# A change to a kernel

A Trainium2 kernel in Tile for eight cores. Each change is traced through the code before it is run; then its result is given, and at the end why.

## The inputs

From the reference program:

~~~python
D_MODEL = 1024
BATCH = 1
SEQ = 1024
DEPTH = 2
N_A_LAYERS = DEPTH // 2
N_B_LAYERS = DEPTH - N_A_LAYERS
RET_HEADS = 4
RET_QK_DIM = D_MODEL // RET_HEADS
RET_V_DIM = 2 * RET_QK_DIM
RET_CHUNK = 128
DIFF_HEAD_DIM = 64
DIFF_HEADS = D_MODEL // (2 * DIFF_HEAD_DIM)
Q_BLOCK = 128
D_FF = ((8 * D_MODEL // 3 + 127) // 128) * 128
CONV_WIDTH = 3
ROPE_BASE = 10000.0
EPS = 1e-6
kernel_name = "yoco_retention_diffattn_convffn"
_drawn_inputs = setup_float32
def setup_float32(seed: int = 0) -> dict:
    key = jax.random.key(0)
    ks = jax.random.split(key, 24)
    D, F = D_MODEL, D_FF
    ret_in = 2 * RET_HEADS * RET_QK_DIM + 2 * RET_HEADS * RET_V_DIM
    ret_v = RET_HEADS * RET_V_DIM
    diff_w = DIFF_HEADS * 2 * DIFF_HEAD_DIM
    def w(k, shape, fan_in):
        return jax.random.normal(k, shape, jnp.float32) * (fan_in ** -0.5)
    def gain(k, shape):
        return 1.0 + 0.02 * jax.random.normal(k, shape, jnp.float32)
    return {
        "x": jax.random.normal(ks[0], (BATCH, SEQ, D), jnp.float32),
        "a_norm_pre": gain(ks[1], (N_A_LAYERS, D)),
        "a_norm_post": gain(ks[2], (N_A_LAYERS, D)),
        "a_w_in": w(ks[3], (N_A_LAYERS, D, ret_in), D),
        "a_w_out": w(ks[4], (N_A_LAYERS, ret_v, D), ret_v),
        "kv_norm": gain(ks[5], (D,)),
        "w_kv": w(ks[6], (D, 2 * diff_w), D),
        "b_norm_pre": gain(ks[7], (N_B_LAYERS, D)),
        "b_norm_post": gain(ks[8], (N_B_LAYERS, D)),
        "b_w_q": w(ks[9], (N_B_LAYERS, D, diff_w), D),
        "b_lambda": 0.1 * jax.random.normal(ks[10], (N_B_LAYERS, 4, DIFF_HEAD_DIM), jnp.float32),
        "b_subln": gain(ks[11], (N_B_LAYERS, 2 * DIFF_HEAD_DIM)),
        "b_w_out": w(ks[12], (N_B_LAYERS, diff_w, D), diff_w),
        "ffn_norm_pre": gain(ks[13], (DEPTH, D)),
        "ffn_norm_post": gain(ks[14], (DEPTH, D)),
        "ffn_w_up": w(ks[15], (DEPTH, D, 2 * F), D),
        "ffn_conv_w": w(ks[16], (DEPTH, CONV_WIDTH, 2 * F), CONV_WIDTH),
        "ffn_conv_b": 0.02 * jax.random.normal(ks[17], (DEPTH, 2 * F), jnp.float32),
        "ffn_w_down": w(ks[18], (DEPTH, F, D), F),
    }
def setup_float32(seed=0):
    import zlib
    import numpy as np
    out = dict(_drawn_inputs(seed))
    spreads = {}
    factors = {'kv_norm': 3.107,
     'b_norm_pre': 4.824,
     'b_norm_post': 17.367,
     'b_subln': 13.553,
     'ffn_norm_post': 3.043}
    for name, (base, spread) in spreads.items():
        noise = np.random.default_rng([zlib.crc32(name.encode()), seed]).standard_normal(out[name].shape)
        drawn = base * np.exp(spread * noise) if base else spread * noise
        out[name] = __import__('jax').numpy.asarray(drawn.astype(out[name].dtype))
    for name, factor in factors.items():
        out[name] = (out[name] * factor).astype(out[name].dtype)
    return out
def setup_inputs():
    return {k: jnp.asarray(v).astype(jnp.bfloat16) for k, v in setup_float32(0).items()}
~~~

## The kernel

This version passes the check below.

~~~python
import math
import numpy as np
from concourse import bass, mybir
BF = mybir.dt.bfloat16
H16 = mybir.dt.float16
F32 = mybir.dt.float32
I32 = mybir.dt.int32
ET = mybir.EngineType
AF = mybir.ActivationFunctionType
OP = mybir.AluOpType
AX = mybir.AxisListType
GROUPS = [list(range(8))]
D = 1024
S = 1024
C = 256
NC = 4
TK = 32
FF = 2816
FL = 352
EPS = 1e-6
FT = [(0, 128), (128, 128), (256, 96)]
def input_shard_spec():
    all8 = ("core_a", "core_b", "hbm")
    return {
        "a_w_out": (None, all8, None),
        "b_w_q": (None, None, all8),
        "b_w_out": (None, all8, None),
        "ffn_w_down": (None, all8, None),
    }
def _f16(a):
    return np.ascontiguousarray(a.astype(np.float16))
def _bf16(a):
    import ml_dtypes
    return np.ascontiguousarray(a.astype(ml_dtypes.bfloat16))
def _decay_tables():
    h = np.arange(4, dtype=np.float64)
    lg = np.log1p(-np.power(2.0, -5.0 - h))
    j = np.arange(128)[:, None]
    d = np.arange(1024)[None, :]
    rel = d - j
    out = np.zeros((8, 128, 1024))
    for r in range(8):
        out[r] = np.where(rel >= 0, np.exp(lg[r // 2] * np.maximum(rel, 0)), 0.0) / 16.0
    two = np.zeros((8, 128, 2, 896))
    two[:, :, 0, :], two[:, :, 1, :] = out[:, :, :896], out[:, :, 128:]
    return _f16(two)
def _rope_tables():
    half = 128
    inv = 1.0 / (10000.0 ** np.linspace(0.0, 1.0, half))
    ang = inv[:, None] * np.arange(S)[None, :]
    return _f16(np.stack([np.cos(ang), np.sin(ang)], axis=1))
class Plan:
    HOP = 120.0
    TICK = 3413.3
    BUSY = 3060.0
    def __init__(self):
        self.t = {"pe": 0.0, "act": 0.0, "dve": 0.0, "pool": 0.0}
        self.w = {}
        self.last = {}
        self.cols = {}
        self.bank = {}
    def pe_time(self, start, cols, rows):
        k = int(start // self.TICK)
        a, b = (self.cols.get(k - i, 0.0) >= self.BUSY for i in (1, 2))
        dur = max(27.0, cols * ((0.513 if b else 0.417) if a else 0.833))
        k = int((start + dur) // self.TICK)
        self.cols[k] = self.cols.get(k, 0.0) + cols * rows / 128.0
        return dur
    @staticmethod
    def span(ap):
        row = ap.ap[0][0]
        es = mybir.dt.size(ap.dtype)
        lo = ap.offset % row if row else ap.offset
        hi = lo + sum((n - 1) * abs(st) for st, n in list(ap.ap)[1:]) + 1
        return ap.tensor.name, lo * es, hi * es
    def rdy(self, ap):
        name, lo, hi = self.span(ap)
        return max([e for a, b, e, _ in self.w.get(name, ()) if a < hi and lo < b], default=0.0)
    def put(self, ap, end, eng=None):
        name, lo, hi = self.span(ap)
        self.w[name] = [x for x in self.w.get(name, ()) if x[0] < lo or x[1] > hi] + [(lo, hi, end, eng)]
    def op(self, eng, out, ins, dur):
        start = max([self.t[eng]] + [self.rdy(a) for a in ins])
        start = max(start, self.rdy(out) - self.HOP)
        banks = [a.tensor.name for a in ins if str(a.space) == "PSUM"]
        for b in banks:
            if self.bank.get(b, (eng,))[0] != eng:
                start = max(start, self.bank[b][1] + self.HOP)
        if eng == "pe":
            dur = self.pe_time(start, *dur)
        for a in ins + [out]:
            self.last[a.tensor.name] = max(self.last.get(a.tensor.name, 0.0), start + dur)
        for b in banks:
            self.bank[b] = (eng, start + dur)
        self.t[eng] = start + dur
        self.put(out, start + dur + self.HOP, eng)
def _n(ap):
    n = 1
    for d in ap.shape[1:]:
        n *= d
    return n
class Eng:
    def __init__(self, plan, eng, real):
        self.plan, self.eng, self.real = plan, eng, real
    def __getattr__(self, name):
        fn = getattr(self.real, name)
        def call(*args, **kw):
            inst = fn(*args, **kw)
            is_ap = lambda v: hasattr(v, "tensor") and hasattr(v, "offset")
            aps = [v for v in list(args) + list(kw.values()) if is_ap(v)]
            out = kw.get("out", args[0] if args else None)
            ins = [a for a in aps if a is not out]
            if self.eng == "pe":
                dur = (_n(out), args[1].shape[0])
            elif self.eng == "act":
                dur = 55 + 0.833 * max(_n(a) for a in ins[:1]) + 93.0 * sum(1 for k in ("scale", "bias") if is_ap(kw.get(k)))
                if "accum_out" in kw:
                    dur += 125
                    ins = [a for a in ins if a is not kw["accum_out"]]
            elif self.eng == "pool":
                dur = 100 + 2.2 * _n(out)
            else:
                n = max(_n(a) for a in aps if _n(a)) if name != "tensor_reduce" else _n(ins[0])
                two = all(mybir.dt.size(a.dtype) == 2 and str(a.space) != "PSUM" for a in aps if _n(a) > 1)
                if name in ("tensor_copy", "tensor_scalar", "memset"):
                    psum = any(str(a.space) == "PSUM" for a in aps)
                    dur = 70 + n * (0.26 if two else (1.04 if psum else 0.52)) + 60.0 * sum(1 for k in ("scalar1", "scalar2") if is_ap(kw.get(k)))
                elif name == "tensor_tensor":
                    dur = 70 + n * (0.52 if two else 1.04)
                else:
                    dur = 70 + n * 1.04
            self.plan.op(self.eng, out, ins, dur)
            if "accum_out" in kw:
                self.plan.put(kw["accum_out"], self.plan.t[self.eng] + Plan.HOP)
            return inst
        return call
def kernel(tc, ins, outs):
    nc = tc.nc
    out = outs[0]
    dec_d = nc.inline_tensor(_decay_tables(), name="dec_tab")
    rope_d = nc.inline_tensor(_rope_tables(), name="rope_tab")
    ident_np = np.eye(128)
    mneg_np = np.where(np.arange(128)[None, :] <= np.arange(128)[:, None], 0.0, -1e38)
    eps_hi = float(_bf16(np.array([EPS]))[0])
    eps_np = np.zeros((128, 128))
    eps_np[0], eps_np[1] = eps_hi, EPS - eps_hi
    one = np.ones((128, 128))
    cst_d = nc.inline_tensor(_bf16(np.stack([ident_np, mneg_np, one / D, one / 512, eps_np, one], axis=1)), name="cst_tab")
    csth_d = nc.inline_tensor(_f16(ident_np), name="csth_tab")
    plan = Plan()
    T, A, V, G = Eng(plan, "pe", nc.tensor), Eng(plan, "act", nc.scalar), Eng(plan, "dve", nc.vector), Eng(plan, "pool", nc.gpsimd)
    lam_init = 0.8 - 0.6 * math.exp(-0.3)
    with (
        tc.sbuf_pool(name="w", bufs=1) as W,
        tc.sbuf_pool(name="xt", bufs=1) as XT,
        tc.sbuf_pool(name="rv", bufs=2) as RV,
        tc.sbuf_pool(name="wk", bufs=2) as K2,
        tc.sbuf_pool(name="k3", bufs=3) as K3,
        tc.sbuf_pool(name="k4", bufs=4) as K4,
        tc.sbuf_pool(name="k1", bufs=1) as K1,
        tc.sbuf_pool(name="sm", bufs=2) as SM,
        tc.sbuf_pool(name="s6", bufs=6) as S6,
        tc.psum_pool(name="ps", bufs=4) as PS,
        tc.psum_pool(name="sc", bufs=2) as SC,
        tc.manual_schedule(engines={ET.PE, ET.Activation, ET.DVE, ET.SP}),
    ):
        pid = nc.sync.partition_id()
        slots1, slots2 = [None] * 4, [None] * 2
        def turn(tile, slots):
            old = slots.pop(0)
            slots.append(tile.tensor.name)
            if old is not None:
                plan.put(tile[:], plan.last.get(old, 0.0) + Plan.HOP)
            return tile
        def sc_next():
            return slots2[0]
        def ps(shape=(128, 2, 256), dt=F32):
            return turn(PS.tile(list(shape), dt, name="pst", tag="pst"), slots1)
        def ps2(shape=(128, 2, 512), dt=F32):
            return turn(SC.tile(list(shape), dt, name="sct", tag="sct"), slots2)
        xin = K3.tile([128, 1024], BF, name="xin", tag="act")
        nc.sync.dma_start(out=xin[:], in_=ins["x"][0].rearrange("(c t) d -> c t d", c=NC)[:, bass.ds(pid * TK, TK), :])
        plan.put(xin[:], 6000.0)
        cst = W.tile([128, 6, 128], BF, name="cst")
        nc.scalar.dma_start(out=cst[:], in_=cst_d[:, :, :])
        identb = cst[:, 0, :]
        mean_d, mean_v = cst[:, 2, :], cst[:, 3, :]
        mneg = cst[:, 1, :]
        gains = W.tile([74, 128], BF, name="gains")
        gpre = W.tile([8, 128], BF, name="gpre")
        nc.scalar.dma_start(out=gpre[:], in_=ins["a_norm_pre"][0, :].rearrange("(t p) -> t p", p=128))
        lamt = W.tile([128, 4, 64], BF, name="lamt")
        gnames = [("a_norm_pre", 0), ("a_norm_post", 0), ("kv_norm", None), ("b_norm_pre", 0), ("b_norm_post", 0),
                  ("ffn_norm_pre", 0), ("ffn_norm_pre", 1), ("ffn_norm_post", 0), ("ffn_norm_post", 1)]
        def load_small():
            nc.sync.dma_start(out=lamt[:], in_=ins["b_lambda"][0].rearrange("a b -> (a b)").partition_broadcast(128).rearrange("p (a b) -> p a b", a=4))
            for i, (n, l) in enumerate(gnames):
                if n in ("ffn_norm_pre", "ffn_norm_post"):
                    continue
                src = ins[n][:] if l is None else ins[n][l, :]
                nc.sync.dma_start(out=gains[i * 8:(i + 1) * 8, :], in_=src.rearrange("(t p) -> t p", p=128))
            for i, n in ((5, "ffn_norm_pre"), (7, "ffn_norm_post")):
                nc.sync.dma_start(out=gains[i * 8:(i + 2) * 8, :], in_=ins[n].rearrange("l (t p) -> (l t) p", p=128))
            nc.sync.dma_start(out=gains[72:73, :], in_=ins["b_subln"][0:1, :])
            nc.sync.dma_start(out=gains[73:74, :], in_=ins["b_subln"][0:1, :])
        win = W.tile([128, 8, 1024], BF, name="win", tag="win")
        wv = ins["a_w_in"][0].rearrange("(t p) f -> p t f", p=128)
        hd = pid // 2
        nc.sync.dma_start(out=win[:, :, 0:256], in_=wv[:, :, bass.ds(hd * 256, 256)])
        nc.sync.dma_start(out=win[:, :, 256:512], in_=wv[:, :, bass.ds(hd * 256 + 1024, 256)])
        csth = W.tile([128, 128], H16, name="csth")
        nc.sync.dma_start(out=csth[:], in_=csth_d[:, :])
        ident = csth[:]
        rope = W.tile([128, 2, 1024], H16, name="rope", tag="rope")
        dec = W.tile([128, 2, 896], H16, name="dec")
        wao = W.tile([128, 2, 1024], BF, name="wao")
        apid = nc.scalar.partition_id()
        def load_p1():
            nc.scalar.dma_start(out=rope[:], in_=rope_d[:, :, :])
            nc.scalar.dma_start(out=win[:, :, 512:768], in_=wv[:, :, bass.ds(apid * 256 + 2048, 256)])
            nc.scalar.dma_start(out=win[:, :, 768:1024], in_=wv[:, :, bass.ds(apid * 256 + 4096, 256)])
            nc.scalar.dma_start(out=dec[:], in_=dec_d[bass.ds(apid, 1), :, :, :].rearrange("a p u f -> (a p) u f"))
            nc.scalar.dma_start(out=wao[:], in_=ins["a_w_out"][0].rearrange("(t p) f -> p t f", p=128))
        cwr = W.tile([16, FL], BF, name="cwr")
        for l in range(2):
            for j in range(4):
                src = ins["ffn_conv_w"][l, j, :] if j < 3 else ins["ffn_conv_b"][l, :]
                src = src.rearrange("(u f) -> u f", u=2)
                nc.sync.dma_start(out=cwr[l * 8 + j * 2:l * 8 + j * 2 + 2, :], in_=src[:, bass.ds(pid * FL, FL)])
        wup = [W.tile([128, 8, 2, FL], BF, name="wup0", tag="wup0"), None]
        wdn = [W.tile([128, 3, 1024], BF, name=f"wdn{l}") for l in range(2)]
        wqkv = W.tile([128, 8, 384], BF, name="wqkv")
        wbo = W.tile([128, 1024], BF, name="wbo")
        def load_up(l, q=nc.sync, us=(0, 1)):
            wu = ins["ffn_w_up"][l].rearrange("(t p) f -> p t f", p=128)
            for u in us:
                q.dma_start(out=wup[l][:, :, u, :], in_=wu[:, :, bass.ds((pid if q is nc.sync else apid) * FL + u * FF, FL)])
        def load_down(l, q=nc.sync):
            wd = ins["ffn_w_down"][l]
            q.dma_start(out=wdn[l][:, 0:2, :], in_=wd[0:256, :].rearrange("(t p) f -> p t f", p=128))
            q.dma_start(out=wdn[l][0:96, 2, :], in_=wd[256:352, :])
        load_small()
        wkv = ins["w_kv"][:, :].rearrange("(t p) f -> p t f", p=128)
        def load_qkv(i):
            src = ins["b_w_q"][0].rearrange("(t p) f -> p t f", p=128) if i == 0 else wkv[:, :, bass.ds(apid * 128 + (i - 1) * 1024, 128)]
            nc.scalar.dma_start(out=wqkv[:, :, i * 128:(i + 1) * 128], in_=src)
        def rsqrt(dst, v, p, n):
            k = 0.375 ** 0.2
            pool = K2 if n >= 128 else S6
            y = pool.tile([128, n], F32, name="nry", tag=f"nry{n}")
            V.tensor_scalar(out=y[:p].bitcast(I32), in0=v.bitcast(I32), scalar1=-0.5, scalar2=1594948968.0, op0=OP.mult, op1=OP.add)
            yield plan.rdy(y[:p])
            t = pool.tile([128, n], F32, name="nrt", tag=f"nrt{n}")
            V.tensor_tensor(out=t[:p], in0=y[:p], in1=v, op=OP.mult)
            yield plan.rdy(t[:p])
            V.tensor_tensor(out=t[:p], in0=t[:p], in1=y[:p], op=OP.mult)
            yield plan.rdy(t[:p])
            V.scalar_tensor_tensor(out=t[:p], in0=t[:p], scalar=-10.0 / 3.0 * k * k, in1=t[:p], op0=OP.add, op1=OP.mult)
            yield plan.rdy(t[:p])
            V.scalar_tensor_tensor(out=dst, in0=t[:p], scalar=5.0 * k ** 4, in1=y[:p], op0=OP.add, op1=OP.mult)
            yield plan.rdy(dst)
        def evac(dst, src):
            A.copy(out=dst, in_=src)
        g0 = W.tile([128, 8], F32, name="g0")
        xres = [W.tile([128, 8, TK], F32, name=f"xres{c}") for c in range(NC)]
        gp = ps([128, 8], BF)
        T.transpose(gp[:], gpre[:, :], identb[0:8, 0:8])
        V.tensor_copy(out=g0[:], in_=gp[:])
        xp = ps2([128, 8, 128], BF)
        for f in range(8):
            T.transpose(xp[:, f, :], xin[:, f * 128:(f + 1) * 128], identb)
        for c in range(NC):
            A.copy(out=xres[c][:], in_=xp[:, :, c * TK:(c + 1) * TK])
        gT = W.tile([128, 74], F32, name="gT")
        gTh = W.tile([128, 74], H16, name="gTh")
        def gbc(t, gi):
            return t[:, gi * 8:(gi + 1) * 8].unsqueeze(2).to_broadcast([128, 8, TK])
        def setup_gains():
            gp = ps([128, 80], BF)
            T.transpose(gp[:, 0:74], gains[:, :], identb[0:74, 0:74])
            V.tensor_copy(out=gT[:], in_=gp[:, 0:74])
            V.tensor_copy(out=gTh[:], in_=gT[:])
        def allgather(dst, src, c):
            with tc.collective(replica_groups=GROUPS, shared_outs=[dst[:]], sems=1, stream=f"s{c}") as cc:
                inc = cc.remote_dma_broadcast_einops(dst[:], src[:], remote_sem=cc.sems[0], repeat="R p f -> S p R f")
                cc.wait_inc(cc.sems[0], inc, acquire=[dst[:]])
            plan.put(dst[:], plan.rdy(src[:]) + 3600)
        def alltoall(dst, src, c):
            with tc.collective(replica_groups=GROUPS, shared_outs=[dst[:]], sems=1, stream=f"s{c}") as cc:
                inc = cc.remote_dma_broadcast_einops(dst[:], src[:], remote_sem=cc.sems[0], rearrange="R p S f -> S p R f")
                cc.wait_inc(cc.sems[0], inc, acquire=[dst[:]])
            plan.put(dst[:], plan.rdy(src[:]) + 3600)
        xT_tiles = {}
        def ag_x(c, src):
            dst = XT.tile([128, 8, C], H16, name=f"xT{c}", tag=f"xT{c}")
            allgather(dst, src, c)
            xT_tiles[c] = dst
            return dst[:].rearrange("p r (f t) -> p r f t", f=8)
        def scale_qkv():
            for t in range(8):
                for lo, hi, gi in ((0, 128, 3), (128, 384, 2)):
                    w = wqkv[:, t, lo:hi]
                    V.tensor_scalar(out=w.bitcast(H16), in0=w, scalar1=gT[:, gi * 8 + t:gi * 8 + t + 1], scalar2=None, op0=OP.mult)
                yield plan.t["dve"] + 2000
        cvT = W.tile([128, 3, 16], F32, name="cvT")
        nlam = W.tile([128, 1], F32, name="nlam")
        subg = W.tile([128, 1], F32, name="subg")
        def setup_late():
            cvp = ps([128, 3, 16], BF)
            for i, (o, n) in enumerate(FT):
                T.transpose(cvp[:n, i, :], cwr[:, o:o + n], identb[0:16, 0:16])
            for i, (o, n) in enumerate(FT):
                V.tensor_copy(out=cvT[:n, i, :], in_=cvp[:n, i, :])
        def setup_lambda():
            lp = SM.tile([128, 2, 64], F32, name="lp")
            lv = lamt[:].rearrange("p (a b) e -> p a b e", b=2)
            V.tensor_tensor(out=lp[:], in0=lv[:, :, 0, :], in1=lv[:, :, 1, :], op=OP.mult)
            ls = SM.tile([128, 2], F32, name="ls")
            V.tensor_reduce(out=ls[:], in_=lp[:], axis=AX.X, op=OP.add)
            le = SM.tile([128, 2], F32, name="le")
            A.activation(out=le[:], in_=ls[:], func=AF.Exp)
            V.tensor_tensor(out=nlam[:], in0=le[:, 1:2], in1=le[:, 0:1], op=OP.subtract)
            V.tensor_scalar(out=nlam[:], in0=nlam[:], scalar1=-lam_init, scalar2=None, op0=OP.add)
            V.tensor_scalar(out=subg[:], in0=gT[:, 72:73], scalar1=1.0 - lam_init, scalar2=None, op0=OP.mult)
        kvv = W.tile([128, 4, 1024], H16, name="kvv", tag="kvv")
        kT = kvv[:, 0:2, :]
        vv = kvv[:, 2:4, :].rearrange("p a (b e) -> p (a b) e", e=256)
        def proj_fm(dst_ps, wt, x):
            for f in range(8):
                T.matmul(dst_ps, wt(f), x[:, :, f, :], start=(f == 0), stop=(f == 7))
                if f == 3:
                    yield plan.t["pe"]
        def tokens_flat(x):
            xv = K2.tile([128, 8, C], H16, name="xv", tag="T8")
            for h in range(2):
                fs = slice(h * 4, h * 4 + 4)
                V.tensor_copy(out=xv[:, fs, :].rearrange("p f (r t) -> p r f t", t=TK), in_=x[:, :, fs, :])
            return xv
        aux = {}
        def spawn(key, gen):
            aux[key] = [plan.t["pe"], gen]
            advance(aux, key)
        def settle(*keys):
            while any(k in aux for k in keys):
                catch_up(min(aux[k][0] for k in keys if k in aux))
        def out_proj(msg, lhs, rhs, ni, wait=()):
            tiles = {}
            early = 2 if ni > 1 else 0
            def part(pr, idx):
                if pr not in tiles:
                    tiles[pr] = ps2()[:, :, 0:C] if pr < early else ps()[:]
                for u in range(2):
                    for i in idx:
                        T.matmul(tiles[pr][:, u, :], lhs(i, pr * 2 + u), rhs(i), start=(i == 0), stop=(i == ni - 1))
            def out(pr):
                evac(msg[:, :, pr * 2:pr * 2 + 2, :], tiles[pr].rearrange("p f (s t) -> p s f t", s=8))
            for pr in range(early):
                part(pr, range(ni - 1))
                yield plan.t["pe"]
            if wait:
                yield "gap", lambda: None if any(k in aux for k in wait) else plan.rdy(rhs(ni - 1))
            else:
                yield "gap", lambda: plan.rdy(rhs(ni - 1))
            for pr in range(4):
                part(pr, [ni - 1] if pr < early else range(ni))
                yield plan.t["pe"]
                out(pr)
        def stage_p1(c, x):
            tok = slice(c * C, (c + 1) * C)
            cosb = rope[:, 0:1, tok].to_broadcast([128, 2, C])
            sinb = rope[:, 1:2, tok].to_broadcast([128, 2, C])
            qT = K2.tile([128, 2, C], H16, name="qT")
            def rope_out(which, raw):
                yield plan.rdy(raw[:])
                ta = K2.tile([128, 2, C], H16, name="rta")
                tb = K2.tile([128, 2, C], H16, name="rtb")
                V.tensor_tensor(out=ta[:], in0=raw[:], in1=cosb, op=OP.mult)
                V.tensor_tensor(out=tb[:], in0=raw[:], in1=sinb, op=OP.mult)
                yield plan.rdy(tb[:])
                dst = [qT[:, 0, :], qT[:, 1, :]] if which == 0 else [kT[:, 0, tok], kT[:, 1, tok]]
                V.tensor_tensor(out=dst[0], in0=ta[:, 0, :], in1=tb[:, 1, :], op=OP.subtract)
                V.tensor_tensor(out=dst[1], in0=tb[:, 0, :], in1=ta[:, 1, :], op=OP.add)
            for which in range(2):
                raw = K4.tile([128, 2, C], H16, name="raw")
                p = ps()
                for hf in range(2):
                    col = which * 256 + hf * 128
                    yield from proj_fm(p[:, hf, :], lambda f: win[:, f, col:col + 128], x)
                    yield plan.t["pe"]
                A.copy(out=raw[:], in_=p[:])
                spawn(("rope", c, which), rope_out(which, raw))
                if which == 0:
                    xv = tokens_flat(x)
            p = ps()
            for m in range(2):
                for f in range(8):
                    T.matmul(p[:, m, :], xv[:, f, m * 128:(m + 1) * 128], win[:, f, 512:768], start=(f == 0), stop=(f == 7))
                yield plan.t["pe"]
            A.copy(out=vv[:, c * 2:c * 2 + 2, :], in_=p[:])
            sg = K2.tile([128, 2, C], H16, name="sg")
            p = ps()
            for e in range(2):
                yield from proj_fm(p[:, e, :], lambda f: win[:, f, 768 + e * 128:768 + (e + 1) * 128], x)
                yield plan.t["pe"]
            if c == 1:
                setup_gains()
                setup_lambda()
            A.activation(out=sg[:], in_=p[:], func=AF.Silu)
            yield "headend"
            settle(("rope", c, 0), ("rope", c, 1))
            sT = K2.tile([128, 8, C], H16, name="sT", tag="T8")
            njb = 2 * (c + 1)
            yield "gap", lambda: max(plan.rdy(qT[:]), plan.rdy(kT[:, :, tok]))
            for k0 in range(0, njb, 2):
                p = ps()
                for k in (k0, k0 + 1):
                    jb = njb - 1 - k
                    lo = 128 if k == 0 else 0
                    for dk in range(2):
                        T.matmul(p[:, k - k0, lo:C], kT[:, dk, jb * 128:(jb + 1) * 128], qT[:, dk, lo:C], start=(dk == 0), stop=(dk == 1))
                yield plan.t["pe"]
                if k0 == 0:
                    V.tensor_tensor(out=sT[:, 0, 128:C], in0=p[:, 0, 128:C], in1=dec[:, 0, 0:128], op=OP.mult)
                    V.tensor_tensor(out=sT[:, 1, :], in0=p[:, 1, :], in1=dec[:, 0, 0:C], op=OP.mult)
                else:
                    off = (k0 - 1) * 128
                    V.tensor_tensor(out=sT[:, k0:k0 + 2, :], in0=p[:], in1=dec[:, :, off:off + C], op=OP.mult)
            gat = K3.tile([128, 2, C], H16, name="gat", tag="act")
            sq = K1.tile([128, 2, C], BF, name="rsq")
            msg = K4.tile([128, 8, 9, TK], H16, name="msg")
            yield "gap", lambda: plan.rdy(sT[:, njb - 1, :])
            op_ = ps()
            for e in range(2):
                ks = [1, 0] + list(range(2, njb))
                for k in ks:
                    lo = 128 if k == 0 else 0
                    T.matmul(op_[:, e, lo:C], vv[:, njb - 1 - k, e * 128:(e + 1) * 128], sT[:, k, lo:C],
                             start=(k == 1), stop=(k == ks[-1]))
                yield plan.t["pe"]
            V.tensor_tensor(out=gat[:], in0=op_[:], in1=sg[:], op=OP.mult)
            A.activation(out=sq[:], in_=op_[:], func=AF.Square)
            yield "gap", lambda: plan.rdy(gat[:])
            yield from out_proj(msg, lambda i, f: wao[:, i, f * 128:(f + 1) * 128], lambda i: gat[:, i, :], 2)
            sp = ps([128, 256])
            for e in range(2):
                T.matmul(sp[:], mean_v, sq[:, e, :], start=(e == 0), stop=(e == 1))
            yield plan.t["pe"]
            evac(msg[:, :, 8, :].bitcast(BF), sp[:].rearrange("p (s t) -> p s t", s=8))
            return msg
        def ex_first(msg, c):
            n = 8 * TK
            rcv = RV.tile([128, 8, 9 * TK], H16, name="rcv")
            alltoall(rcv, msg[:].rearrange("p s f t -> p s (f t)"), c)
            yield plan.rdy(rcv[:])
            rv = rcv[:].rearrange("p (h u) f -> p h u f", u=2)
            hs = K2.tile([128, 4, 8, TK], H16, name="hs")
            hq = K2.tile([128, 4, TK], F32, name="hq")
            V.scalar_tensor_tensor(out=hq[:], in0=rv[:, :, 0, n:].bitcast(BF), scalar=EPS, in1=rv[:, :, 1, n:].bitcast(BF), op0=OP.add, op1=OP.add)
            yield plan.t["dve"]
            V.tensor_tensor(out=hs[:].rearrange("p h f t -> p h (f t)"), in0=rv[:, :, 0, 0:n], in1=rv[:, :, 1, 0:n], op=OP.add)
            r4 = K2.tile([128, 4 * TK], H16, name="r4")
            yield from rsqrt(r4[:], hq[:].rearrange("p h t -> p (h t)"), 128, 4 * TK)
            r4v = r4[:].rearrange("p (h t) -> p h t", h=4)
            V.tensor_tensor(out=hs[:], in0=hs[:], in1=r4v.unsqueeze(2).to_broadcast([128, 4, 8, TK]), op=OP.mult)
            yield plan.rdy(hs[:])
            h2 = K2.tile([128, 2, n], H16, name="h2")
            hv = hs[:].rearrange("p h f t -> p h (f t)")
            V.tensor_tensor(out=h2[:], in0=hv[:, 0:2], in1=hv[:, 2:4], op=OP.add)
            yield plan.rdy(h2[:])
            y = K3.tile([128, 8, TK], H16, name="ysum")
            V.tensor_tensor(out=y[:].rearrange("p f t -> p (f t)"), in0=h2[:, 0], in1=h2[:, 1], op=OP.add)
            yield plan.rdy(y[:])
            return y
        def ex_sum(msg, c):
            y = K3.tile([128, 8, TK], H16, name="ysum")
            yv = y[:].rearrange("p f t -> p (f t)")
            src = msg[:, :, 0:8, :].rearrange("p s f t -> p s (f t)")
            with tc.collective(replica_groups=GROUPS, shared_outs=[yv], shared_ins=[src], sems=1, stream=f"s{c}") as cc:
                inc = cc.remote_dma_broadcast_einops(yv, src, remote_sem=cc.sems[0], reduce="R p S f -> S p f", op=OP.add)
                cc.wait_inc(cc.sems[0], inc, acquire=[yv], acquire_for_writing=[src])
            plan.put(y[:], plan.rdy(msg[:, :, 0:8, :]) + 5500)
            yield plan.rdy(y[:])
            return y
        def square(src):
            sq = K4.tile([128, 8, TK], BF, name="esq")
            A.activation(out=sq[:], in_=src, func=AF.Square)
            return sq
        def token_rstd(sq, dt):
            p = ps([128, TK])
            T.matmul(p[:, 0:TK], cst[0:2, 4, :], cst[0:2, 5, 0:TK], start=True, stop=False)
            for f in range(8):
                T.matmul(p[:, 0:TK], mean_d, sq[:, f, :], start=False, stop=(f == 7))
            yield plan.rdy(p[:, 0:TK])
            r = S6.tile([128, TK], dt, name="trs", tag=f"trs{dt}")
            yield from rsqrt(r[:], p[:, 0:TK], 128, TK)
            return r[:].unsqueeze(1).to_broadcast([128, 8, TK])
        def post(y, c, gi, pre, last=False):
            sq = square(y[:])
            yg = K4.tile([128, 8, TK], H16, name="yg", tag="yg")
            G.tensor_tensor(out=yg[:], in0=y[:], in1=gbc(gTh, gi), op=OP.mult)
            yield plan.rdy(sq[:])
            r1 = yield from token_rstd(sq, H16)
            y2 = K4.tile([128, 8, TK], H16, name="y2", tag="yg")
            V.tensor_tensor(out=y2[:], in0=yg[:], in1=r1, op=OP.mult)
            yield plan.rdy(y2[:])
            if last:
                xo = K2.tile([128, 8, TK], BF, name="xo", tag="xn")
                V.tensor_tensor(out=xo[:], in0=xres[c][:], in1=y2[:], op=OP.add)
                yield plan.rdy(xo[:])
                return xo
            V.tensor_tensor(out=xres[c][:], in0=xres[c][:], in1=y2[:], op=OP.add)
            yield plan.rdy(xres[c][:])
            return (yield from pre_norm(c, None if pre is None else gbc(gT, pre)))
        def pre_norm(c, gain, eng=G):
            sq = square(xres[c][:])
            src = xres[c]
            if gain is not None:
                src = K4.tile([128, 8, TK], F32, name="xg", tag="yg")
                eng.tensor_tensor(out=src[:], in0=xres[c][:], in1=gain, op=OP.mult)
            yield plan.rdy(sq[:])
            r2 = yield from token_rstd(sq, F32)
            xn = K4.tile([128, 8, TK], H16, name="xn", tag="xn")
            V.tensor_tensor(out=xn[:], in0=src[:], in1=r2, op=OP.mult)
            return xn
        halo = [W.tile([128, 6, 2], H16, name=f"halo{l}") for l in range(2)]
        def stage_f(l, c, x):
            act = K3.tile([128, 3, C], H16, name="act", tag="act")
            def conv(i, n, p, hb, hc, hv):
                A.copy(out=hb[:n, :, 2:C + 2], in_=p[:n])
                cvs = [cvT[:, i, l * 8 + u:l * 8 + 8:2] for u in range(2)]
                for u in range(2):
                    A.activation(out=hc[:n, u, :], in_=p[:n, u, :], func=AF.Identity, scale=cvs[u][:n, 2:3], bias=cvs[u][:n, 3:4])
                t1 = K4.tile([128, 2, 2, C], H16, name="t1", tag="ta")
                yield plan.rdy(hb[:n, :, 2:C + 2])
                for j in (0, 1):
                    for u in range(2):
                        V.tensor_scalar(out=t1[:n, j, u, :], in0=hb[:n, u, j:j + C], scalar1=cvs[u][:n, j:j + 1], scalar2=None, op0=OP.mult)
                    yield plan.t["dve"]
                yield plan.rdy(t1[:n])
                V.tensor_tensor(out=t1[:n, 0], in0=t1[:n, 0], in1=t1[:n, 1], op=OP.add)
                yield max(plan.rdy(t1[:n, 0]), plan.rdy(hc[:n]))
                V.tensor_tensor(out=hc[:n], in0=hc[:n], in1=t1[:n, 0], op=OP.add)
                yield plan.rdy(hc[:n])
                while l == 1 and len(exps_written) < NC:
                    yield plan.t["pe"] + 500.0
                A.activation(out=hc[:n, 0, :], in_=hc[:n, 0, :], func=AF.Silu)
                yield plan.rdy(hc[:n])
                V.tensor_tensor(out=act[:n, i, :], in0=hc[:n, 0, :], in1=hc[:n, 1, :], op=OP.mult)
            for i, (o, n) in enumerate(FT):
                hb = K4.tile([128, 2, C + 2], H16, name="hb")
                hc = K4.tile([128, 2, C], H16, name="hc", tag="raw")
                hv = halo[l][:n, i * 2:i * 2 + 2, :]
                if c == 0:
                    V.memset(hb[:n, :, 0:2], 0.0)
                else:
                    V.tensor_copy(out=hb[:n, :, 0:2], in_=hv)
                p = ps()
                for u in range(2):
                    yield from proj_fm(p[:n, u, :], lambda f: wup[l][:, f, u, o:o + n], x)
                    yield plan.t["pe"]
                if c < NC - 1:
                    A.copy(out=hv, in_=p[:n, :, C - 2:C])
                spawn((l, c, i), conv(i, n, p, hb, hc, hv))
                if i > 0:
                    if l == 1 and len(exps_written) < NC:
                        yield "gap", lambda: None if len(exps_written) < NC else 0.0
                    settle((l, c, i - 1))
                if i == 1:
                    yield "headend"
            settle((l, c, 1))
            yield "gap", lambda: plan.rdy(act[:, 1, :])
            msg = K4.tile([128, 8, 9, TK], H16, name="msg")
            yield from out_proj(msg, lambda i, f: wdn[l][:FT[i][1], i, f * 128:(f + 1) * 128], lambda i: act[:FT[i][1], i, :], 3, [(l, c, 2)])
            return msg
        k2 = {}
        def stage_q(c, x):
            ka, v2 = k2["k"], k2["v"]
            tok = slice(c * C, (c + 1) * C)
            nkb = 2 * (c + 1)
            qa = k2["q"][c]
            p = ps([128, 256])
            yield from proj_fm(p[:], lambda f: wqkv[:, f, 0:128].bitcast(H16), x)
            yield plan.t["pe"]
            for u in range(2):
                A.mul(out=qa[0:64, u, :], in_=p[u * 64:(u + 1) * 64, :], mul=0.125)
            xv = tokens_flat(x)
            p = ps([128, 256])
            yield from proj_fm(p[:], lambda f: wqkv[:, f, 128:256].bitcast(H16), x)
            yield plan.t["pe"]
            for u in range(2):
                V.tensor_copy(out=ka[0:64, u, tok], in_=p[u * 64:(u + 1) * 64, :])
            p = ps([128, 2, 128])
            for m in range(2):
                for f in range(8):
                    T.matmul(p[:, m, :], xv[:, f, m * 128:(m + 1) * 128], wqkv[:, f, 256:384].bitcast(H16), start=(f == 0), stop=(f == 7))
            yield plan.t["pe"]
            A.copy(out=v2[:, c * 2:c * 2 + 2, 0:128], in_=p[:])
            yield "headend"
            nm = S6.tile([128, 2, 2], F32, name="nm")
            nmh = S6.tile([128, 2, 2], H16, name="nmh")
            def row_scores(dst, u, m, wd):
                for n0 in range(0, wd, 512):
                    n1 = min(wd, n0 + 512)
                    last = n1 == wd
                    T.matmul(dst[:, n0:n1], qa[:, u, m * 128:(m + 1) * 128], ka[:, u, n0:n1], start=True, stop=not last)
                    if last:
                        T.matmul(dst[:, wd - 128:wd], identb, mneg, start=False, stop=True)
            yield "gap", lambda: max(plan.rdy(qa[0:64]), plan.rdy(ka[0:64, :, tok]))
            for m in range(2):
                wd = (c * 2 + m + 1) * 128
                if wd <= 512:
                    sp = ps2()
                    for u in range(2):
                        row_scores(sp[:, u, :], u, m, wd)
                    yield plan.t["pe"]
                    V.tensor_reduce(out=nm[:, :, m], in_=sp[:, :, 0:wd], axis=AX.X, op=OP.max, negate=True)
                    yield "gap", lambda: plan.last[sc_next()]
                else:
                    for u in range(2):
                        sp = ps2([128, 1024])
                        row_scores(sp, u, m, wd)
                        yield plan.t["pe"]
                        V.tensor_reduce(out=nm[:, u, m:m + 1], in_=sp[:, 0:wd], axis=AX.X, op=OP.max, negate=True)
                        yield "gap", lambda: plan.last[sc_next()]
            V.tensor_copy(out=nmh[:], in_=nm[:])
            yield "gap", lambda: plan.rdy(nmh[:])
            pm = ps()
            for u in range(2):
                for m in range(2):
                    T.matmul(pm[64:65, u, m * 128:(m + 1) * 128], nmh[:, u, m:m + 1], ident, start=True, stop=True)
            A.copy(out=qa[64:65, :, :], in_=pm[64:65, :, :])
            yield "gap", lambda: plan.rdy(qa[64:65])
            pt = W.tile([128, 2, 8, C], H16, name="pT", tag=("pT", "kvv", "wup0", "pT")[c])
            for k0 in range(0, nkb, 2):
                sp = ps2((128, 2, 2, 256))
                diag = k0 == nkb - 2
                for u in range(2):
                    for kk in range(2):
                        kb = k0 + kk
                        lo = 128 * kk if diag else 0
                        T.matmul(sp[:, u, kk, lo:C], ka[:, u, kb * 128:(kb + 1) * 128], qa[:, u, lo:C], start=True, stop=not diag)
                        if diag:
                            T.matmul(sp[:, u, kk, lo:lo + 128], mneg, identb, start=False, stop=True)
                yield plan.t["pe"]
                if diag:
                    A.activation(out=pt[:, :, k0, :], in_=sp[:, :, 0, :], func=AF.Exp)
                    A.activation(out=pt[:, :, k0 + 1, 128:C], in_=sp[:, :, 1, 128:C], func=AF.Exp)
                else:
                    A.activation(out=pt[:, :, k0:k0 + 2, :], in_=sp[:], func=AF.Exp)
                yield "gap", lambda: plan.last[sc_next()]
            exps_written.append(c)
            yield "gap", lambda: plan.rdy(pt[:, :, nkb - 1, 128:C])
            av = ps2()
            for m in range(2):
                t = c * 2 + m
                for u in range(2):
                    for kb in range(t + 1):
                        T.matmul(av[:, m, u * 129:(u + 1) * 129], pt[:, u, kb, m * 128:(m + 1) * 128], v2[:, kb, :],
                                 start=(kb == 0), stop=(kb == t))
                yield plan.t["pe"]
            osb = K3.tile([128, 2, 128], F32, name="osb")
            on = K3.tile([128, 2, 128], H16, name="on")
            def combine():
                avv = av[:, :, 0:258].rearrange("p m (u e) -> p m u e", u=2)
                ell = S6.tile([128, 2, 2], F32, name="ell")
                kk = S6.tile([128, 2], F32, name="kk")
                eo = S6.tile([128, 2], F32, name="eo")
                ro = S6.tile([128, 2], F32, name="ro")
                oss = S6.tile([128, 2], F32, name="oss")
                V.tensor_copy(out=ell[:], in_=avv[:, :, :, 128])
                A.copy(out=osb[:], in_=av[:, :, 0:128])
                yield plan.rdy(ell[:])
                V.reciprocal(out=kk[:], in_=ell[:, :, 1])
                V.scalar_tensor_tensor(out=eo[:], in0=ell[:, :, 0], scalar=EPS, in1=ell[:, :, 0], op0=OP.mult, op1=OP.mult)
                yield plan.rdy(kk[:])
                V.scalar_tensor_tensor(out=kk[:], in0=kk[:], scalar=nlam[:], in1=ell[:, :, 0], op0=OP.mult, op1=OP.mult)
                yield max(plan.rdy(kk[:]), plan.rdy(osb[:]))
                for m in range(2):
                    V.scalar_tensor_tensor(out=osb[:, m, :], in0=av[:, m, 129:257], scalar=kk[:, m:m + 1], in1=osb[:, m, :], op0=OP.mult, op1=OP.add)
                    oj = K2.tile([128, 128], BF, name="oj")
                    A.activation(out=oj[:], in_=osb[:, m, :], func=AF.Square, accum_out=oss[:, m:m + 1])
                yield plan.rdy(oss[:])
                V.scalar_tensor_tensor(out=eo[:], in0=oss[:], scalar=1.0 / 128, in1=eo[:], op0=OP.mult, op1=OP.add)
                yield plan.rdy(eo[:])
                yield from rsqrt(ro[:], eo[:], 128, 2)
                for m in range(2):
                    V.tensor_scalar(out=on[:, m, :], in0=osb[:, m, :], scalar1=ro[:, m:m + 1], scalar2=None, op0=OP.mult)
            spawn(("comb", c), combine())
            yield "gap", lambda: None if ("comb", c) in aux else plan.rdy(on[:])
            op_ = ps([128, 2, 128], H16)
            for m in range(2):
                T.transpose(op_[:, m, :], on[:, m, :], ident)
            onT = K3.tile([128, C], H16, name="onT")
            V.tensor_scalar(out=onT[:], in0=op_[:].rearrange("p m t -> p (m t)"), scalar1=subg[:], scalar2=None, op0=OP.mult)
            msg = K4.tile([128, 8, 9, TK], H16, name="msg")
            yield from out_proj(msg, lambda i, f: wbo[:, f * 128:(f + 1) * 128], lambda i: onT[:], 1)
            return msg
        def finish(c, xo):
            tp = ps([128, 2, 128], BF)
            for f in range(8):
                q = f // 2 * TK
                T.transpose(tp[q:q + TK, f % 2, :], xo[:, f, :], identb, tile_position=(0, q))
            osend = K2.tile([128, 256], BF, name="osend")
            V.tensor_copy(out=osend[:], in_=tp[:].rearrange("p f t -> p (f t)"))
            og = XT.tile([128, 8, C], BF, name=f"xT{c}", tag=f"xT{c}")
            allgather(og, osend, c)
            for q in range(4):
                nc.sync.dma_start(out=out[0, c * C:(c + 1) * C, q * 256:(q + 1) * 256].rearrange("(r p) f -> p r f", p=TK),
                                  in_=og[q * TK:(q + 1) * TK, :, :])
        xa = [None] * NC
        g0b = g0[:].unsqueeze(2).to_broadcast([128, 8, TK])
        def start(c):
            xn = yield from pre_norm(c, g0b, V)
            xa[c] = ag_x(c, xn[:].rearrange("p f t -> p (f t)"))
            yield plan.rdy(xT_tiles[c][:])
        for _ in start(0):
            pass
        load_p1()
        stages = [
            (lambda c, x: stage_p1(c, x), ex_first, 1, 5),
            (lambda c, x: stage_f(0, c, x), ex_sum, 7, None),
            (lambda c, x: stage_q(c, x), ex_sum, 4, 6),
            (lambda c, x: stage_f(1, c, x), ex_sum, 8, None),
        ]
        def exchange(s, c, msg):
            y = yield from stages[s][1](msg, c)
            last = s == 3
            xn = yield from post(y, c, stages[s][2], stages[s][3], last)
            if last:
                finish(c, xn)
                return
            xa[c] = ag_x(c, xn[:].rearrange("p f t -> p (f t)"))
            yield plan.rdy(xT_tiles[c][:])
        def before(s, c):
            if (s, c) == (0, 1):
                load_up(0, nc.scalar)
                load_down(0, nc.scalar)
            if (s, c) == (0, 3):
                setup_late()
                load_qkv(0)
            if (s, c) == (1, 0):
                load_qkv(1)
                load_qkv(2)
                wup[1] = W.tile([128, 8, 2, FL], BF, name="wup1", tag="win")
            if (s, c) == (1, 1):
                load_up(1, nc.scalar, (0,))
                spawn("qkv", scale_qkv())
                k2["k"] = W.tile([128, 2, 1024], H16, name="ka", tag="rope")
                k2["v"] = W.tile([128, 8, 129], H16, name="v2")
                nc.gpsimd.memset(k2["k"][64:128, :, :], 0.0)
                nc.gpsimd.memset(k2["k"][64:65, :, :], 1.0)
                k2["q"] = [W.tile([128, 2, C], H16, name=f"qa{i}", tag=f"qa{i}") for i in range(NC)]
                for t in k2["q"]:
                    nc.gpsimd.memset(t[64:128, :, :], 0.0)
                nc.gpsimd.memset(k2["v"][:, :, 128:129], 1.0)
            if (s, c) == (1, 2):
                load_up(1, nc.scalar, (1,))
            if (s, c) == (1, 3):
                nc.scalar.dma_start(out=wbo[:], in_=ins["b_w_out"][0])
            if (s, c) == (2, 0):
                settle("qkv")
            if (s, c) == (2, 1):
                load_down(1, nc.scalar)
        live = {c: [9000.0 * c + 5000.0, start(c)] for c in range(1, NC)}
        def advance(group, k):
            try:
                group[k][0] = next(group[k][1])
            except StopIteration:
                del group[k]
        def pending():
            return [(v[0], i, g, k) for i, g in enumerate((live, aux)) for k, v in g.items()]
        def catch_up(t):
            while True:
                due = [d for d in pending() if d[0] <= t]
                if not due:
                    return
                _, _, g, k = min(due, key=lambda d: d[:2])
                advance(g, k)
        order = [(s, c) for s in range(4) for c in range(NC)]
        begun, head_done, needs = {}, set(), {}
        exps_written = []
        def need_of(k):
            return needs[k]() if k in needs else plan.rdy(xT_tiles[k[1]][:])
        def step(k):
            if k not in begun:
                before(*k)
                begun[k] = stages[k[0]][0](k[1], xa[k[1]])
            needs[k] = lambda: 0.0
            try:
                v = next(begun[k])
            except StopIteration as e:
                order.remove(k)
                live[k[1]] = [0.0, exchange(*k, e.value)]
                advance(live, k[1])
                return
            if v == "headend":
                head_done.add(k)
            elif isinstance(v, tuple):
                needs[k] = v[1]
        def candidates():
            out = [order[0]]
            for j in (1, 2):
                if j >= len(order):
                    break
                k = order[j]
                if k[1] in live:
                    break
                whole = k[0] == 2 and all(a[0] == 2 and a in head_done for a in order[:j])
                if not whole and (j > 1 or k in head_done):
                    break
                out.append(k)
            return out
        while order:
            catch_up(plan.t["pe"])
            k = order[0]
            if k[1] in live:
                catch_up(min(d[0] for d in pending()))
                continue
            now = plan.t["pe"] + 300
            best = None
            for q in candidates():
                t = need_of(q)
                if t is not None and (best is None or t < best[0]):
                    best = (t, q)
                if best is not None and best[0] <= now:
                    break
            nxt = min((d[0] for d in pending()), default=None)
            if best is None or (best[0] > now and nxt is not None and nxt < best[0]):
                catch_up(nxt)
            else:
                step(best[1])
        while live:
            catch_up(min(d[0] for d in pending()))
~~~

## The check

Each version is built for the chip and then run in the instruction-level simulator with its race detector on. The run must end, and the outputs must be finite and agree with the reference within bounds. A version can fail by a data race, a semaphore race, a deadlock, NaN or inf, wrong values, a read of memory that it has not written, or a refusal by the build. The simulator fills memory that was never written with NaN and refuses most reads of bytes that still belong to an earlier tile. Tile gives a tile its slot at its first write; tiles of one tag take their slots in the order in which the code first writes them, while other ready work may be reordered; a deadlock over slots is found when the kernel is built.

## Change 1, to the kernel above

~~~diff
--- before.py
+++ after.py
@@ -50,7 +50,7 @@
     ang = inv[:, None] * np.arange(S)[None, :]
     return _f16(np.stack([np.cos(ang), np.sin(ang)], axis=1))
 class Plan:
-    HOP = 120.0
+    HOP = {"pe": 197.0, "act": 150.0, "dve": 135.0, "pool": 150.0, None: 0.0}
     TICK = 3413.3
     BUSY = 3060.0
     def __init__(self):
@@ -73,19 +73,19 @@
         lo = ap.offset % row if row else ap.offset
         hi = lo + sum((n - 1) * abs(st) for st, n in list(ap.ap)[1:]) + 1
         return ap.tensor.name, lo * es, hi * es
-    def rdy(self, ap):
+    def rdy(self, ap, writer=None):
         name, lo, hi = self.span(ap)
-        return max([e for a, b, e, _ in self.w.get(name, ()) if a < hi and lo < b], default=0.0)
+        return max([e + self.HOP[s] * (writer is None or s != writer) for a, b, e, s in self.w.get(name, ()) if a < hi and lo < b], default=0.0)
     def put(self, ap, end, eng=None):
         name, lo, hi = self.span(ap)
         self.w[name] = [x for x in self.w.get(name, ()) if x[0] < lo or x[1] > hi] + [(lo, hi, end, eng)]
     def op(self, eng, out, ins, dur):
         start = max([self.t[eng]] + [self.rdy(a) for a in ins])
-        start = max(start, self.rdy(out) - self.HOP)
+        start = max(start, self.rdy(out, eng))
         banks = [a.tensor.name for a in ins if str(a.space) == "PSUM"]
         for b in banks:
             if self.bank.get(b, (eng,))[0] != eng:
-                start = max(start, self.bank[b][1] + self.HOP)
+                start = max(start, self.bank[b][1] + self.HOP[self.bank[b][0]])
         if eng == "pe":
             dur = self.pe_time(start, *dur)
         for a in ins + [out]:
@@ -93,7 +93,7 @@
         for b in banks:
             self.bank[b] = (eng, start + dur)
         self.t[eng] = start + dur
-        self.put(out, start + dur + self.HOP, eng)
+        self.put(out, start + dur, eng)
 def _n(ap):
     n = 1
     for d in ap.shape[1:]:
@@ -131,7 +131,7 @@
                     dur = 70 + n * 1.04
             self.plan.op(self.eng, out, ins, dur)
             if "accum_out" in kw:
-                self.plan.put(kw["accum_out"], self.plan.t[self.eng] + Plan.HOP)
+                self.plan.put(kw["accum_out"], self.plan.t[self.eng], self.eng)
             return inst
         return call
 def kernel(tc, ins, outs):
@@ -170,7 +170,7 @@
             old = slots.pop(0)
             slots.append(tile.tensor.name)
             if old is not None:
-                plan.put(tile[:], plan.last.get(old, 0.0) + Plan.HOP)
+                plan.put(tile[:], plan.last.get(old, 0.0) + 155.0)
             return tile
         def sc_next():
             return slots2[0]
@@ -391,6 +391,9 @@
                 spawn(("rope", c, which), rope_out(which, raw))
                 if which == 0:
                     xv = tokens_flat(x)
+                if c == 1 and which == 1:
+                    setup_gains()
+                    setup_lambda()
             p = ps()
             for m in range(2):
                 for f in range(8):
@@ -402,9 +405,6 @@
             for e in range(2):
                 yield from proj_fm(p[:, e, :], lambda f: win[:, f, 768 + e * 128:768 + (e + 1) * 128], x)
                 yield plan.t["pe"]
-            if c == 1:
-                setup_gains()
-                setup_lambda()
             A.activation(out=sg[:], in_=p[:], func=AF.Silu)
             yield "headend"
             settle(("rope", c, 0), ("rope", c, 1))
~~~

### Trace

Step 1. The hunks in order.
- `HOP` becomes a dict keyed by engine, with a `None` entry of 0.0.
- `rdy` gains `writer` and adds the hop of the engine that wrote. `op` calls `self.rdy(out, eng)` and indexes `HOP` by the bank's last engine. `put` stores the end without a hop.
- The `accum_out` put now carries the engine.
- `turn` uses a literal 155.0.
- `setup_gains()` and `setup_lambda()` move from after the gate projection of `stage_p1(1)` to just after its k projection. They touch `gains`, `identb`, one `pst` PSUM tile, `gT`, `gTh`, `lamt`, `lp`, `ls`, `le`, `nlam` and `subg`.

No device tile, shape, tag or bufs changes. The first four hunks act only on the Python model that picks the order of emission.

Step 2. Does any old scalar use of `HOP` survive and raise a type error? The passing text uses it in `rdy(out) - self.HOP`, `self.bank[b][1] + self.HOP`, `start + dur + self.HOP`, the `accum_out` put and `turn`. All five are rewritten. Nothing in the generators names `HOP`.

Step 3. Can a key be missing? Entries in `w` carry `s` from `put`. The engines are "pe", "act", "dve" and "pool". Manual puts (`xin`, `dst`, `y`, `turn`) leave `eng=None`, which maps to 0.0. `bank[b][0]` is always an engine name, since `op` sets it to `(eng, start + dur)`. The boolean factor `(writer is None or s != writer)` multiplies a float. The unpacking `for a, b, e, s` matches the four-tuple, and it does not shadow anything used afterwards.

Step 4. Do the model's numbers keep their sense? For a DVE result ending at 1000, the old `rdy` gave 1120 and the new one gives 1135. A PE result gains 197 instead of 120. For `out`, an old write by the same engine now adds nothing, and one by another engine adds its hop. A slot turned by `turn` reads `last + 155`. Times are finite and never fall, so the scheduler still progresses where the yields are of the form `plan.rdy(...)`. No semaphore comes from these values: the Tile dependencies come from accesses, so a wrong estimate cannot by itself make a race.

Step 5. Does the moved block read anything unwritten? `gains` rows 0 to 73 are loaded by `load_small()`, which is called before any stage: seven norm vectors by the two loops' halves, and rows 72 and 73 from `b_subln`. The loop skips indices 5 to 8, and `((5, "ffn_norm_pre"), (7, "ffn_norm_post"))` fills rows 40 to 71. `lamt` is loaded there as well. `subg` reads `gT[:, 72:73]`, which `setup_gains` has just written. The order between the two calls is unchanged.

Step 6. Who reads `gT` and `gTh` first? `post` does, by `gbc(gTh, gi)` in the exchange of (0,0). The emission must put the write first. The write now comes after two projections of (0,1), not four, so 32 projection matmuls of 256 columns come off its path. At 0.417 ns per column that is about 3.4 us earlier. The exchange must first pass `alltoall` (3600), the head sum and a five-operation `rsqrt`. Stage (0,1) can also start its head in the gaps of (0,0), because `candidates` admits `order[1]`. The move widens this margin.

Step 7. PSUM at the new place. At `which == 1` the k tile `p` has been read by `A.copy(out=raw[:], in_=p[:])`, already emitted. `gp = ps([128, 80], BF)` is then written by PE and read at once by `V.tensor_copy`, both emitted back to back. In the old place the gate tile was still unread when `gp` was taken, so fewer tiles are held now. The transpose writes 74 bf16 elements from an even start: an even count, unit step, so each lands at its own address, as the Trainium skill's PSUM page describes for 2-byte transposes.

Step 8. Neighbours on the engines. On DVE the two gain copies come after the first part of `rope_out`, which has only yielded. Its multiplies follow later and need `raw` from ACT, which needs no `gT`. On ACT the `Exp` of `le` now precedes the copy of `vv`. It waits on DVE's `ls`, which waits on `lamt` and `gp`. PE's `gp` transpose waits only on the DMA and on a slot whose readers are emitted. No cycle appears. The table-set change costs time only.

Step 9. The emission order as a whole may shift, so can slots deadlock? A tile held over yields is the danger. In `out_proj` the two `early` tiles fill both `sct` slots, but a competing head stops at "headend" before any `ps2`, and a stage 2 output projection uses `early = 0`. The `token_rstd` tile is held from its matmuls to the second DVE operation of `rsqrt`. `catch_up(plan.t["pe"])` runs before each step, and a head takes a `pst` tile per roughly 1.7 us, so four turns need several microseconds of DVE lag. Extra hops of at most 197 ns are small against that.

Step 10. Can the scheduler itself loop? `yield plan.t["pe"] + 500.0` in `conv` returns the same value if PE has not moved. If `catch_up(nxt)` is called with exactly that value while `exps_written` has fewer than four entries, the `due` list never empties. This needs (3,0) started, its conv waiting, and the need of (2,3) more than 500 ns past PE. With ACT exps of 908 ns and PE groups of 427 ns, the usual gap is about 908 - 427 - 155 = 326, which the longer turn shrinks from 481. Work of conv 1 on ACT could stretch it past 500. Whether it does depends on the exact schedule, which cannot be formed here. The hazard exists already, and the hunks only move the times. It remains open.

Step 11. Values. The arithmetic, the operands and the accumulation groups are untouched, and `gT` feeds `scale_qkv` far later. The races Tile would have to guard are the same accesses in a slightly different order.

Step 12. Weighing. The riskiest new access is the `gains` transpose and the `gT` write at their earlier place. It is closed by `load_small()` before the stages and by the later `gbc(gTh, gi)`. What remains is a schedule-dependent stall: the 500 ns polling loop of Step 10 or a slot cycle as in Step 9, both filed under D. Neither is shown to be met, so the forecast is a pass.

Verdict before the run: it passes the check (chance of passing: 80 in 100).

### Result

The version passed the check.

## Why change 1 passed

A near version read memory that it had not written, or went out of bounds:

~~~text
concourse.bass_interp.WorkerFailure: Worker process crashed during simulation: 1 (exit code 1), 2 (exit code 1), 3 (exit code 1), 5 (exit code 1), 7 (exit code 1), 8 (exit code 1)
Worker 1 raised RuntimeError: Attempt to read data for sbuf tensor gTh_195 (id: 28) accessed memory that's uninitialized
(The other workers' errors are in this exception's `raised`, and on stderr.)
~~~

From that version to this one:

~~~diff
--- before.py
+++ after.py
@@ -74,7 +74,7 @@
         hi = lo + sum((n - 1) * abs(st) for st, n in list(ap.ap)[1:]) + 1
         return ap.tensor.name, lo * es, hi * es
-    def rdy(self, ap):
+    def rdy(self, ap, writer=None):
         name, lo, hi = self.span(ap)
-        return max([e + self.HOP[s] for a, b, e, s in self.w.get(name, ()) if a < hi and lo < b], default=0.0)
+        return max([e + self.HOP[s] * (writer is None or s != writer) for a, b, e, s in self.w.get(name, ()) if a < hi and lo < b], default=0.0)
     def put(self, ap, end, eng=None):
         name, lo, hi = self.span(ap)
@@ -82,5 +82,5 @@
     def op(self, eng, out, ins, dur):
         start = max([self.t[eng]] + [self.rdy(a) for a in ins])
-        start = max(start, self.rdy(out) - 150.0)
+        start = max(start, self.rdy(out, eng))
         banks = [a.tensor.name for a in ins if str(a.space) == "PSUM"]
         for b in banks:
@@ -392,4 +392,7 @@
                 if which == 0:
                     xv = tokens_flat(x)
+                if c == 1 and which == 1:
+                    setup_gains()
+                    setup_lambda()
             p = ps()
             for m in range(2):
@@ -403,7 +406,4 @@
                 yield from proj_fm(p[:, e, :], lambda f: win[:, f, 768 + e * 128:768 + (e + 1) * 128], x)
                 yield plan.t["pe"]
-            if c == 1:
-                setup_gains()
-                setup_lambda()
             A.activation(out=sg[:], in_=p[:], func=AF.Silu)
             yield "headend"
~~~

The weak point is the order in which the program emits the write and the first read of `gTh`. `setup_gains()` writes it inside `stage_p1(1)`. `post`, in the exchange of (0,0), reads it by `in1=gbc(gTh, gi)`. No dependency puts one first: the model's times decide when `catch_up` advances the exchange, and a read emitted before its write finds nothing written.

The near version already had the per-engine `HOP` but called `setup_gains()` only after the gate projection. Its run stopped on `sbuf tensor gTh_195` as uninitialized; the message names no instruction, but the code reads `gTh` only in `post`, and of the exchanges only that of (0,0) can be advanced before `stage_p1(1)` has called `setup_gains()`.

This version calls it under `if c == 1 and which == 1:`, before the v and gate projections. That takes 32 matmuls of 256 columns off the write's path, about 3.4 us at 0.417 ns per column, and the write is now emitted first. Its source is ready: `load_small()` precedes all stages.

In the passing kernel only the timing under a uniform `HOP = 120.0` kept the late call ahead of the read. The near diff also changes `rdy(out)`, which moves times; its share was not run separately. The deciding rule comes from the code, and the message confirms it.

On a chip. No chip run of this version is shown, and a pass in the simulator leaves that open.

The trace in hindsight. The forecast was right, and step 6 decided it, naming the reader and the earlier write. It assumed the old margin was positive; the near run shows that under its own times, with per-engine hops, it was not, and step 6 never computes it. The late call was not run with this version's `rdy(out, eng)`.

Step 5 is false: "seven norm vectors". The first loop loads five and the two `ffn` loads bring four, nine in seven DMAs. Step 6 is false on `gT`: `setup_gains()` and `setup_lambda()` read it first, and only `gTh` has its first read in `post`. Step 9 is false: "a head takes a pst tile per roughly 1.7 us". In `stage_q` a tile takes 8 matmuls of 256 columns, or 16 of 128, about 0.85 us.

Step 10 says itself that the exact schedule cannot be formed. The pass settles that its polling loop and step 9's slot cycle are not met here; the polling code stands in the passing kernel too.

To carry over. When a change alters the time estimates by which a kernel chooses its emission order, check each one-time setup write against its first reader in another generator. Place the write where the reader cannot be emitted first, rather than trust the old timing margin.
